# A change to a kernel

A Trainium2 kernel in raw Bass. Each change is traced through the code before it is run; then its result is given, and at the end why.

## The inputs

From the reference program:

~~~python
D_MODEL = 1024
BATCH = 1
SEQ = 512
DEPTH = 1
D_MIX = D_MODEL
D_POOL = D_MIX // 2
POOL_WINDOWS = (2, 4, 8, 16)
N_POOL_GROUPS = len(POOL_WINDOWS)
POOL_GROUP = D_POOL // N_POOL_GROUPS
D_SSM = D_MIX - D_POOL
SSM_GROUP = 16
N_SSM_GROUPS = D_SSM // SSM_GROUP
SSM_STATE = 64
N_DIR = 2
DT_MIN = 0.001
DT_MAX = 0.1
N_EXPERT_GROUPS = 4
EXPERTS_PER_GROUP = 8
TOP_K_IN_GROUP = 2
D_EXPERT = D_MODEL // 4
D_PLE = 256
RMS_EPS = 1e-6
kernel_name = 'hymba_pool_s5_hmoe_block'
F32 = jnp.float32
~~~

The reference program's inputs, by name, type and shape:

~~~text
x: float32 [1, 512, 1024]
p: float32 [1, 1, 512, 256]
g_mix: float32 [1, 1024]
w_in: float32 [1, 1024, 1024]
pool_w: float32 [1, 4, 128, 128]
pool_scale: float32 [1, 512]
ssm_a_re: float32 [1, 2, 32, 64]
ssm_a_im: float32 [1, 2, 32, 64]
ssm_log_dt: float32 [1, 2, 32]
ssm_b_re: float32 [1, 2, 32, 64, 16]
ssm_b_im: float32 [1, 2, 32, 64, 16]
ssm_c_re: float32 [1, 2, 32, 16, 64]
ssm_c_im: float32 [1, 2, 32, 16, 64]
ssm_d: float32 [1, 512]
glu_w: float32 [1, 512, 512]
glu_b: float32 [1, 512]
w_out: float32 [1, 1024, 1024]
g_ffn: float32 [1, 1024]
router_grp_w: float32 [1, 1024, 4]
router_grp_b: float32 [1, 4]
router_exp_w: float32 [1, 4, 1024, 8]
router_exp_b: float32 [1, 4, 8]
exp_w_gate: float32 [1, 4, 8, 1024, 256]
exp_w_up: float32 [1, 4, 8, 1024, 256]
exp_w_down: float32 [1, 4, 8, 256, 1024]
g_ple: float32 [1, 1024]
ple_gate_w: float32 [1, 1024, 1024]
ple_gate_b: float32 [1, 1024]
ple_proj_w: float32 [1, 256, 1024]
g_final: float32 [1024]
~~~

## The kernel

This version passes the check below. Parts that the changes do not touch are left out, as marked.

~~~python
from contextlib import ExitStack
import concourse.bass as bass
import numpy as np
from concourse import mybir
ALU = mybir.AluOpType
ACT = mybir.ActivationFunctionType
AX = mybir.AxisListType
F32 = mybir.dt.float32
I32 = mybir.dt.int32
P = 128
T = 512
DM = 1024
NT = T // P
KC = DM // P
DP = 512
WINDOWS = (2, 4, 8, 16)
PAD = 8
PW_ = T + 2 * PAD
G = 32
CH = 16
NS = 64
L = 8
NCH = T // L
GB = 8
NB = G // GB
NG = 4
NEG = 8
NE = NG * NEG
DE = 256
DPLE = 256
EPS = 1e-6
CAP = 64
ROUNDS = T // CAP
PIECE = 2048
NPIECE = 22
LOADS = 8
YBUF = 3
XBUF = 2
TWO_PI = 6.283185307179586
PI_LO = 3.1415925
# ... lines 41 to 43 left out
ROUND = 12582912.0
EMPTY = 2 * T
# ... lines 46 to 64 left out
C_ID, C_TRI, C_ONE, C_EDGE, C_NUM, C_LOW, C_PAIR, C_HALF, C_PLACE, C_END = (
    0, 128, 256, 384, 448, 480, 488, 496, 497, 625)
def at(t, parts, off, dims):
    p0, p1 = parts
    width = t.shape[1]
    return bass.AP(t, p0 * width + off, [[width, p1 - p0]] + [list(d) for d in dims])
def dr(a, off, dims):
    return bass.AP(a.tensor, off, [list(d) for d in dims])
def least(eng, sem, value):
    if isinstance(value, int) and value <= 0:
        return
    eng.wait_ge(sem, value)
class Chain:
    def __init__(self, eng, sem):
        self.eng, self.sem, self.n = eng, sem, 0
    def do(self, ins):
        ins.then_inc(self.sem, 1)
        self.n += 1
        return self.n
    def settle(self):
        self.eng.wait_ge(self.sem, self.n)
def build(nc, A, out):
    ctx = ExitStack()
    with ctx:
        def sb(name, width, dt=F32):
            return ctx.enter_context(nc.sbuf_tensor(name, [P, width], dt))
        def sem(name):
            return ctx.enter_context(nc.semaphore(name))
        def scratch(name, shape, dt=F32):
            return nc.dram_tensor(name, shape, dt, kind="Internal").ap()
        ALL = (0, P)
        FWD, BWD = (0, NS), (NS, P)
# ... lines 97 to 101 left out
        zbuf = sb("zbuf", NB * T + 4 * PW_)
        cst = sb("cst", C_END)
        rw = sb("rw", KC * (NG + NE))
        vec = sb("vec", 24 + 20)
# ... lines 106 to 118 left out
        bank = [ctx.enter_context(nc.psum_tensor(f"bank{k}", [P, 512], F32)) for k in range(8)]
        V_MIX, V_FFN, V_PLE, V_POOL, V_D, V_GLU = 0, 8, 36, 24, 28, 32
# ... lines 121 to 123 left out
        R_CW, R_CWN = 0, 4608
        R_U = 9216
        R_BB, R_BBI = R_U + 2048, R_U + 2048 + 528
        R_CL = R_BB + 1056
        R_W = R_CL + 1024
        R_T = R_W + 2048
        R_X = R_T + 4096
        R_CRAW = R_CW
        R_K = R_W
        R_PW = R_T
        R_PC = R_PW + 18 * G
        R_CS, R_CD = R_PC + 27 * G, R_PC + 27 * G + 512
        R_TMP = R_CD + 512
        R_GLU = R_T
        R_Y = R_U
        R_YC = R_X
        R_ZG = R_X + 2048
        R_LAM = R_X
        R_BRAW = R_X + 2560
        assert R_TMP + 1152 <= R_X and R_X + 65 * 64 <= 12 * PIECE
        B_KB, KB = 0, 48
        M_WT, M_XO, M_XN = 0, 0, 0
        M_PT, M_PW = 4096, 4096 + 2 * PW_
        M_XT, M_SG, M_HT, M_Y, M_XG = 0, 2048, 2304, 2560, 4096
        Z_SSM, Z_POOL = 0, NB * T
        Q = {}
# ... lines 150 to 168 left out
        ld_x = [sem(f"ld_x{t}") for t in range(NT)]
        ld_wout0, ld_wout1, ld_glu, ld_ppw, ld_wple, ld_fin = (
            sem(n) for n in ("ld_wout0", "ld_wout1", "ld_glu", "ld_ppw", "ld_wple", "ld_fin"))
        gu_ready = [sem(f"gu_ready{k}") for k in range(LOADS)]
        down_ready = [sem(f"down_ready{k}") for k in range(LOADS)]
        h_stored, h_back = sem("h_stored"), sem("h_back")
        dve_step, pool_step = sem("dve_step"), sem("pool_step")
        ss_done, rms_root, rstd_done, turned_ps, ut_done = (
            sem(n) for n in ("ss_done", "rms_root", "rstd_done", "turned_ps", "ut_done"))
        xn_done, vec_done = sem("xn_done"), sem("vec_done")
        c_ps, c_done, lam_dt, lam_arg, lam_exp, lam_red, lam_sin, lam_done, lam_ps = (
            sem(n) for n in ("c_ps", "c_done", "lam_dt", "lam_arg", "lam_exp", "lam_red", "lam_sin",
                             "lam_done", "lam_ps"))
        ld_gain, kb_done = sem("ld_gain"), sem("kb_done")
        pow_done, pin_done = sem("pow_done"), sem("pin_done")
        win_ps, zs_done, zs_stored = sem("win_ps"), sem("zs_done"), sem("zs_stored")
        u_ready = [sem(f"u_ready{m}") for m in range(NB)]
        w_built, wt_ps, wt_done, e_ps, e_done = (
            sem(n) for n in ("w_built", "wt_ps", "wt_done", "e_ps", "e_done"))
        cw_built, k_ps, k_done, k_stored, toep_ready, tu_done = (
            sem(n) for n in ("cw_built", "k_ps", "k_done", "k_stored", "toep_ready", "tu_done"))
        zp_ps, zp_done, diff_done, a_ps, a_done, wo0_ps, wo0_sb, wo0_done = (
            sem(n) for n in ("zp_ps", "zp_done", "diff_done", "a_ps", "a_done", "wo0_ps", "wo0_sb", "wo0_done"))
# ... lines 192 to 207 left out
        ld_pairs = [sem(f"ld_pairs{t}") for t in range(NT)]
        comb, ld_wple1, gate_ps, gate_in, gate_sb, gated, fin_done = (
            sem(n) for n in ("comb", "ld_wple1", "gate_ps", "gate_in", "gate_sb", "gated", "fin_done"))
        stored, half_root = sem("stored"), sem("half_root")
        ident = at(cst, ALL, C_ID, [[1, P]])
        ident32 = at(cst, (0, 32), C_ID, [[1, 32]])
        B_PIN, B_TMP, B_WT = 2, 3, 4
        E_BANK = (6, 6, 6, 4)
        PS_A2, PS_T1, PS_T2 = 0, 4 * G, 6 * G
        K_BANK = (2, 1, 6, 7, 4, 5)
        Y_BANK, A_BANK = (0, 1, 2, 4), (5, 6, 7)
        YT_BANK, G_BANK = (3, 0, 5, 1), (2, 4, 7, 6)
        XO_CUT = (0, 12, 24, 36, 48, 58, NCH)
        ZP_ORDER, M_ORDER = (3, 2, 1, 0), (0, 2, 1, 3)
        def y_split(b):
            return (at(ring, ALL, R_Y + b // 2 * 2 * T + b % 2 * 4 * CH, [[CH, 4], [P, L], [1, CH]]),
                    at(bank[Y_BANK[b]], ALL, 0, [[P, 4], [CH, L], [1, CH]]))
        PP_BANK = (0, 2, 6, 7)
        ROOT3 = tuple(NT + t + 1 for t in range(NT))
        ROOT4 = tuple(2 * NT + t + 1 for t in range(NT))
        def place(p):
            i = p % NPIECE
            return ((ring, i * PIECE) if i < 12 else (big, (i - 12) * PIECE) if i < 16 else
                    (zbuf, (i - 16) * PIECE) if i < 18 else (h, (i - 18) * PIECE) if i < 20 else (ut, (i - 20) * PIECE))
        E_RN, E_SG, E_O = 2 * PIECE, 4 * PIECE, 2 * PIECE
        E_PPW, E_PIN, E_PPT = 10 * PIECE, 11 * PIECE, 11 * PIECE + NT * DPLE
        E_WPLE = (8 * PIECE, 0)
        O_SLOT = 9 * PIECE
        M_GF, M_BP = 4096, 5120
# ... lines 237 to 242 left out
        def vcol(c):
            return at(vec, ALL, c, [[1, 1]])
        def lam(k):
            return at(ring, (0, G), R_LAM + k * P, [[1, P]])
        def most(eng):
            return eng.value_load(at(flag, (0, 1), 0, [[1, 1]]), min_val=0, max_val=T)
        def load_piece(eng, e, k, to, done):
            w = (wg_d, wu_d, wd_d)[k]
            eng.dma_start(at(to[0], ALL, to[1], [[1, PIECE]]),
                          w[e].rearrange("(p j) f -> p (j f)", p=P)).then_inc(done, 16)
        def weights(eng, p):
            e, k = p // 3, p % 3
            load_piece(eng, e, k, place(p), gu_ready[e % LOADS] if k < 2 else down_ready[e % LOADS])
        @block.sync
        def _(sp):
# ... lines 258 to 260 left out
            sp.dma_start(at(big, ALL, 0, [[DP, KC], [1, DP]]),
                         dr(A["w_in"], DP, [[KC * DM, P], [DM, KC], [1, DP]])).then_inc(ld_win0, 16)
            for n, name in enumerate(("ssm_b_re", "ssm_b_im")):
                for d in range(2):
# ... lines 265 to 272 left out
            for n, name in enumerate(("pool_scale", "ssm_d", "glu_b")):
                sp.dma_start(at(vrow, (4 * n, 4 * n + 4), 0, [[1, P]]),
                             dr(A[name], 0, [[P, 4], [1, P]])).then_inc(ld_vec, 16)
            sp.dma_start(at(vec, ALL, V_FFN, [[1, KC]]), dr(A["g_ffn"], 0, [[KC, P], [1, KC]])).then_inc(ld_vec, 16)
            sp.dma_start(at(vrow, (12, 20), 0, [[1, P]]), dr(A["g_ple"], 0, [[P, KC], [1, P]])).then_inc(ld_vec, 16)
            sp.dma_start(at(big, ALL, KC * DP, [[DP, KC], [1, DP]]),
                         dr(A["w_in"], 0, [[KC * DM, P], [DM, KC], [1, DP]])).then_inc(ld_win1, 16)
            sp.wait_ge(turned_ps, 1)
            sp.dma_start(at(moe, ALL, M_PW, [[P, 4], [1, P]]),
# ... lines 282 to 292 left out
            for m in range(NB):
                sp.wait_ge(zs_done, m + 1)
                for g in range(GB):
                    sp.dma_start(dr(z_d, (m * GB + g) * NCH, [[G * NCH, CH], [CH * G * NCH, L], [1, NCH]]),
# ... lines 297 to 299 left out
                sp.dma_start(at(ring, ALL, R_U + m * T, [[1, T]]),
                             dr(z_d, m * T, [[G * NCH, P], [1, T]])).then_inc(u_ready[m], 16)
            sp.wait_ge(k_ps, 6)
            sp.dma_start(at(big, ALL, 0, [[DM, 4], [1, DM]]),
# ... lines 304 to 314 left out
            for s in range(L):
                sp.dma_start(at(ring, (CH * s, CH * s + CH), R_T, [[P, G], [1, P]]),
                             dr(k_d, (L - 1 - s) * CH, [[15 * CH, CH], [CH * 15 * CH, G], [1, P]])
                             ).then_inc(toep_ready, 16)
            sp.wait_ge(zp_ps, NB)
            sp.dma_start(at(big, ALL, 4 * DM, [[DM, 4], [1, DM]]),
                         dr(A["w_out"], 4 * P * DM, [[DM, P], [P * DM, 4], [1, DM]])).then_inc(ld_wout1, 16)
            sp.wait_ge(tu_done, 1)
            sp.dma_start(at(ring, ALL, R_GLU, [[DP, 4], [1, DP]]),
                         dr(A["glu_w"], 0, [[DP, P], [P * DP, 4], [1, DP]])).then_inc(ld_glu, 16)
            sp.wait_ge(y_ps, NB)
            for p in range(4):
# ... lines 327 to 368 left out
            def load_gate(half, done):
                sp.dma_start(at(ring, ALL, E_WPLE[half], [[512, KC], [1, 512]]),
                             dr(A["ple_gate_w"], half * 512, [[DM, P], [P * DM, KC], [1, 512]])).then_inc(done, 16)
# ... lines 372 to 396 left out
        def _(act):
            def copy(o, i, signal):
                act.activation(o, i, ACT.Copy).then_inc(signal, 1)
            def mean_root(src, junk, ss, t, done):
                act.activation(junk, src, ACT.Square, accum_out=at(small, ALL, ss + t, [[1, 1]])).then_inc(done, 1)
            def warm(k, function=ACT.Sqrt):
                act.activation(at(small, ALL, S_WARM + k, [[1, 1]]), at(small, ALL, S_EPS, [[1, 1]]), function)
            def take(j, gain):
                act.activation(at(ut, ALL, j * T, [[1, T]]), bank[j][:, :], ACT.Copy, scale=vcol(gain + j)
                               ).then_inc(ut_done, 1)
            act.dma_start(at(vec, ALL, V_MIX, [[1, KC]]), dr(A["g_mix"], 0, [[KC, P], [1, KC]])).then_inc(ld_gain, 16)
            for n, name in enumerate(("ssm_a_re", "ssm_a_im")):
                act.dma_start(at(ring, (0, G), R_LAM + n * P, [[NS, 2], [1, NS]]),
                              dr(A[name], 0, [[NS, G], [G * NS, 2], [1, NS]])).then_inc(ld_small, 16)
            for d in range(2):
                act.dma_start(at(ring, (0, G), R_LAM + 2 * P + d, [[1, 1]]),
                              dr(A["ssm_log_dt"], d * G, [[1, G], [1, 1]])).then_inc(ld_small, 16)
            act.wait_ge(eps_set, 1)
            warm(0, ACT.Sqrt)
# ... lines 416 to 423 left out
                           ACT.Exp).then_inc(lam_dt, 1)
            act.wait_ge(lam_arg, 1)
            act.activation(lam(4), lam(3), ACT.Exp).then_inc(lam_exp, 1)
            warm(1, ACT.Sin)
            act.wait_ge(lam_red, 1)
            act.activation(lam(8), lam(7), ACT.Sin).then_inc(lam_sin, 1)
            act.activation(lam(9), lam(7), ACT.Sin, scale=0.5).then_inc(lam_sin, 1)
            act.wait_ge(turned_ps, 1)
            act.wait_ge(ld_gain, 16)
            for j in range(0, KC, 2):
                take(j, V_MIX)
            def zs_out(m):
                act.wait_ge(win_ps, m + 1)
                copy(at(zbuf, ALL, Z_SSM + m * T, [[1, NCH], [NCH, L]]),
                     at(bank[m % 2], ALL, 0, [[L, NCH], [1, L]]), zs_done)
            zs_out(0)
            act.wait_ge(pow_done, 1)
            for ri in range(2):
                pw = R_PW + ri * 9 * G
                copy(at(bank[B_PIN], FWD, ri * L * G, [[G, L], [1, G]]),
                     at(ring, FWD, pw + 7 * G, [[-G, L], [1, G]]), pin_done)
                copy(at(bank[B_PIN], BWD, ri * L * G, [[1, L * G]]), at(ring, BWD, pw, [[1, L * G]]), pin_done)
            act.wait_ge(c_ps, 1)
            act.activation(at(ring, ALL, R_CL, [[1, 512]]), bank[4][:, :], ACT.Copy).then_inc(c_done, 1)
            act.activation(at(ring, ALL, R_CL + 512, [[1, 512]]), bank[5][:, :], ACT.Copy, scale=-1.0
                           ).then_inc(c_done, 1)
            act.activation(at(vec, ALL, V_POOL, [[1, 20]]), bank[6][:, 0:20], ACT.Copy).then_inc(vec_done, 1)
            def wt_out(b, hb):
                act.wait_ge(wt_ps, 2 * b + hb + 1)
                if b >= 2:
                    act.wait_ge(e_ps, b - 1)
                for ri in range(2):
                    copy(at(moe, ALL, M_WT + (b % 2) * 2048 + ri * 1024 + hb * 512, [[1, 512]]),
                         bank[B_WT + ri][:, :], wt_done)
            def e_out(b):
                act.wait_ge(e_ps, b + 1)
                src = bank[E_BANK[b]]
                copy(at(ring, FWD, R_X + 64 + b * GB, [[1, GB], [64, NCH]]),
                     at(src, FWD, 0, [[NCH, GB], [1, NCH]]), e_done)
                copy(at(ring, BWD, R_X + 64 * NCH + b * GB, [[1, GB], [-64, NCH]]),
                     at(src, BWD, 0, [[NCH, GB], [1, NCH]]), e_done)
            def zp_out(i):
                act.wait_ge(zp_ps, i + 1)
                copy(at(zbuf, ALL, Z_POOL + ZP_ORDER[i] * PW_ + PAD, [[1, T]]), bank[i % 2][:, :], zp_done)
            def xo_out(c):
                a, b = XO_CUT[c:c + 2]
                act.wait_ge(scan_b, b - 2)
                copy(at(moe, FWD, M_XO + a, [[NCH, 2 * G], [1, b - a]]),
                     at(ring, FWD, R_X + 64 * a, [[1, 2 * G], [64, b - a]]), xo_fwd)
                if b < NCH:
                    copy(at(moe, BWD, M_XO + NCH - b, [[NCH, 2 * G], [1, b - a]]),
                         at(ring, BWD, R_X + 64 * (b - 1), [[1, 2 * G], [-64, b - a]]), xo_bwd)
            zs_out(1)
# ... lines 477 to 499 left out
            def a_out(i):
                m = ZP_ORDER[i]
                act.wait_ge(a_ps, i + 1)
                act.activation(at(ut, ALL, m * T, [[1, T]]), bank[A_BANK[i % 3]][:, :], ACT.Copy, scale=vcol(V_POOL + m)
                               ).then_inc(a_done, 1)
# ... lines 505 to 510 left out
            def wo0_out(n):
                act.wait_ge(wo0_ps, n + 1)
                least(act, wo0_done, n - 1)
                copy(at(moe, ALL, M_PT + (n % 2) * 512, [[1, 512]]), bank[A_BANK[n % 3]][:, :], wo0_sb)
# ... lines 515 to 553 left out
            def silu(e):
                act.wait_ge(gu_ps, e + 1)
                least(act, hg_sb, 2 * e)
                act.activation(at(moe, (0, CAP), M_SG, [[1, DE]]), at(bank[1 + e % 2], (0, CAP), 0, [[1, DE]]),
                               ACT.Silu).then_inc(sg_sb, 1)
            def y_out(e):
                act.wait_ge(dn_ps, e + 1)
                least(act, ys_stored[e % YBUF], e // YBUF * 16)
                copy(at(moe, ALL, M_Y + e % YBUF * 512, [[1, 512]]), bank[4 + e % 2][:, :], dn_sb)
# ... lines 563 to 587 left out
            def root(ss, rs, junk, t, count):
                mean_root(at(h, ALL, t * DM, [[1, DM]]), at(ring, ALL, junk + t * DM, [[1, DM]]), ss, t, ss_done)
                act.wait_ge(ss_done, NT + count)
                act.activation(at(small, ALL, rs + t, [[1, 1]]), at(small, ALL, ss + t, [[1, 1]]), ACT.Sqrt,
                               bias=at(small, ALL, S_EPS, [[1, 1]]), scale=1.0 / DM).then_inc(rms_root, 1)
            def sigmoid(n):
                act.wait_ge(gate_in, n + 1)
                sg = at(ring, ALL, E_SG + n * 512, [[1, 512]])
                act.activation(sg, sg, ACT.Sigmoid).then_inc(gate_sb, 1)
            def norm3(t):
                act.wait_ge(comb, 4 * (t + 1))
                root(S_SS3, S_RS3, E_RN, t, ROOT3[t])
            def norm4(t):
                act.wait_ge(gated, 2 * (t + 1))
                root(S_SS4, S_RS4, E_SG, t, ROOT4[t])
            def square_half(n, col):
                act.wait_ge(gated, n + 1)
                act.activation(at(ring, ALL, E_SG + n * 512, [[1, 512]]), at(h, ALL, n * 512, [[1, 512]]), ACT.Square,
                               accum_out=at(small, ALL, col, [[1, 1]])).then_inc(ss_done, 1)
            for t in range(NT - 1):
                norm3(t)
# ... lines 609 to 625 left out
        def _(dve):
            own = Chain(dve, dve_step)
            def tt(o, a, b, op):
                return dve.tensor_tensor(o, a, b, op)
            def seq(ins):
                own.do(ins)
                own.settle()
            def inverse(col, n, count):
                dve.wait_ge(rms_root, count)
                o = at(small, ALL, col, [[1, n]])
                dve.reciprocal(o, o).then_inc(rstd_done, 1)
                dve.wait_ge(rstd_done, count)
            def normalise(dst, base, t, col):
                return dve.tensor_scalar(at(dst, ALL, base + t * DM, [[1, P], [P, KC]]),
                                         at(h, ALL, t * DM, [[KC, P], [1, KC]]),
                                         at(small, ALL, col + t, [[1, 1]]), None, ALU.mult)
            dve.memset(at(small, ALL, S_EPS, [[1, 1]]), EPS).then_inc(eps_set, 1)
            for t in range(NT):
                inverse(S_RS + t, 1, t + 1)
                normalise(moe, M_XN, t, S_RS).then_inc(xn_done, 1)
            gdn = [[NS, 2], [1, NS]]
            are, aim, dt = lam(0), lam(1), at(ring, (0, G), R_LAM + 2 * P + 2, [[1, 2], [0, NS]])
            def lam3(k):
                return at(ring, (0, G), R_LAM + k * P, gdn)
            dve.wait_ge(lam_dt, 1)
            tt(lam3(3), lam3(0), dt, ALU.mult).then_inc(lam_arg, 1)
            seq(tt(lam3(5), lam3(1), dt, ALU.mult))
            seq(dve.tensor_scalar(lam(6), lam(5), 1.0 / TWO_PI, ROUND, ALU.mult, ALU.add))
            seq(dve.tensor_scalar(lam(6), lam(6), ROUND, None, ALU.subtract))
            seq(dve.scalar_tensor_tensor(lam(5), lam(6), -TP1, lam(5), ALU.mult, ALU.add))
            seq(dve.scalar_tensor_tensor(lam(5), lam(6), -TP2, lam(5), ALU.mult, ALU.add))
            seq(dve.scalar_tensor_tensor(lam(5), lam(6), -TP3, lam(5), ALU.mult, ALU.add))
            dve.tensor_scalar(lam(7), lam(5), PI_LO, -PI_LO, ALU.min, ALU.max).then_inc(lam_red, 1)
            dve.wait_ge(turned_ps, 1)
            dve.wait_ge(ld_gain, 16)
            for j in range(1, KC, 2):
                dve.tensor_scalar(at(ut, ALL, j * T, [[1, T]]), bank[j][:, :], vcol(V_MIX + j), None, ALU.mult
                                  ).then_inc(ut_done, 1)
            seq(tt(lam(10), are, are, ALU.mult))
            seq(tt(lam(11), aim, aim, ALU.mult))
            seq(tt(lam(10), lam(10), lam(11), ALU.add))
            seq(dve.reciprocal(lam(10), lam(10)))
            dve.wait_ge(lam_sin, 2)
            seq(tt(lam(9), lam(9), lam(9), ALU.mult))
            seq(dve.tensor_scalar(lam(9), lam(9), -2.0, 1.0, ALU.mult, ALU.add))
# ... lines 671 to 682 left out
            def grid(off, dims):
                return at(ring, ALL, off, dims)
# ... lines 685 to 726 left out
            def e_out(b):
                dve.wait_ge(e_ps, b + 1)
                src = bank[E_BANK[b] + 1]
                dve.tensor_copy(at(ring, FWD, R_X + 64 + G + b * GB, [[1, GB], [64, NCH]]),
                                at(src, FWD, 0, [[NCH, GB], [1, NCH]])).then_inc(e_done, 1)
                dve.tensor_copy(at(ring, BWD, R_X + 64 * NCH + G + b * GB, [[1, GB], [-64, NCH]]),
                                at(src, BWD, 0, [[NCH, GB], [1, NCH]])).then_inc(e_done, 1)
            dve.wait_ge(pin_done, 4)
            for b in range(NB):
# ... lines 736 to 760 left out
            seq(dve.tensor_copy(at(bank[B_TMP], ALL, PS_A2, [[1, 4 * G]]), at(small, ALL, S_A2, [[1, 4 * G]])))
            dve.wait_ge(win_ps, NB)
            kb = [[KB * G, 2], [KB, G], [1, CH]]
            bb = [[R_BBI - R_BB, 2], [CH, G], [1, CH]]
# ... lines 765 to 778 left out
            def scan_step(n):
                prev, new = R_X + n * 64 + 64, R_X + n * 64 + 128
                tt(t1, a_re2, grid(prev, [[G, 2], [1, G]]), ALU.mult).then_inc(scan_a, 1)
                tt(t2, a_im2, grid(prev, [[G, 2], [1, G]]), ALU.mult).then_inc(scan_a, 1)
                dve.wait_ge(scan_a, n * 3 + 1)
                tt(grid(new, [[1, 2 * G]]), grid(new, [[1, 2 * G]]), at(lanes, ALL, PS_T1, [[1, 2 * G]]),
                   ALU.add).then_inc(scan_a, 1)
                dve.wait_ge(scan_a, n * 3 + 3)
                tt(grid(new, [[G, 2], [1, G]]), grid(new, [[G, 2], [1, G]]),
                   at(lanes, ALL, PS_T2 + G, [[-G, 2], [1, G]]), ALU.add).then_inc(scan_b, 1)
                dve.wait_ge(scan_b, n + 1)
# ... lines 790 to 801 left out
            for m in range(NB):
                dve.wait_ge(gate_done, m + 1)
                tt(at(ut, ALL, (4 + m) * T, [[1, L], [L, NCH]]), at(ring, ALL, R_ZG + m * T, [[NCH, L], [1, NCH]]),
                   at(ring, ALL, R_YC + m * T, [[NCH, L], [1, NCH]]), ALU.mult).then_inc(cat_done, 1)
            def residual(t):
                for n in (2 * t, 2 * t + 1):
                    dve.wait_ge(wo1_ps, n + 1)
                    hv = at(h, ALL, n * 512, [[1, 512]])
                    tt(hv, bank[n][:, :], hv, ALU.add).then_inc(h_done, 1)
            def norm(t):
                inverse(S_RS2 + t, 1, NT + 1 + t)
                normalise(zbuf, 0, t, S_RS2).then_inc(v_done, 1)
            def turned(t, count, gain, signal):
                dve.wait_ge(turned_ps, count)
                for n in range(2):
                    tt(at(ut, ALL, 4 * n * T + t * P, [[T, 4], [1, P]]), at(bank[2 * t + n], ALL, 0, [[P, 4], [1, P]]),
                       at(vec, ALL, gain + 4 * n, [[1, 4], [0, P]]), ALU.mult).then_inc(signal, 1)
            def logits(t):
                dve.wait_ge(log_ps, t + 1)
                tt_l = at(logit, ALL, t * 36, [[1, 36]])
                dve.tensor_copy(tt_l, bank[2 * t][:, 0:36]).then_inc(logit_sb, 1)
# ... lines 823 to 838 left out
            def qv(name, dims, off=0):
                return at(ut, ALL, Q[name] + off, dims)
            def cv(off, dims):
                return at(cst, ALL, off, dims)
            def peak(o, i, op=ALU.max):
                seq(dve.tensor_reduce(o, i, AX.X, op))
# ... lines 845 to 858 left out
            def first_best(src, best, a, b, hot):
                peak(qv(best, one), qv(src, eight))
                seq(tt(qv(a, eight), qv(src, eight), qv(best, [[1, NT], [0, NEG]]), ALU.is_equal))
                seq(tt(qv(a, eight), qv(a, eight), cv(C_LOW, [[0, NT], [1, NEG]]), ALU.mult))
                peak(qv(b, one), qv(a, eight))
                seq(tt(qv(hot, eight), qv(a, eight), qv(b, [[1, NT], [0, NEG]]), ALU.is_equal))
# ... lines 865 to 898 left out
            def tokens(o, table, done):
                dve.tensor_scalar(o, table, 1, None, ALU.logical_shift_right).then_inc(done, 1)
            def half_rows(o, table, done):
                dve.tensor_scalar(o, table, 2.0, cv(C_HALF, [[1, 1]]), ALU.mult, ALU.add).then_inc(done, 1)
# ... lines 903 to 907 left out
            def x_out(k, signal):
                for n in range(2):
                    tt(at(moe, ALL, M_XT + k * DM + n * 512, [[P, 4], [1, P]]), at(bank[n * 6], ALL, 0, [[P, 4], [1, P]]),
                       at(vec, ALL, V_FFN + 4 * n, [[1, 4], [0, P]]), ALU.mult).then_inc(signal, 1)
            def hidden(src, signal):
                for j in range(2):
                    tt(at(vrow, (j * CAP, j * CAP + CAP), 0, [[1, P]]), at(moe, (0, CAP), M_SG + j, [[2, P]]),
                       at(src, (CAP, P), j, [[2, P]]), ALU.mult).then_inc(signal, 1)
            def x_step(q):
                dve.wait_ge(xT_ps, q + 1)
                least(dve, gu_ps, 2 * q - 2)
                x_out(q % 2, xT_sb)
            def step(e):
                dve.wait_ge(sg_sb, e + 1)
                least(dve, hT_ps, e)
                hidden(bank[1 + e % 2], hg_sb)
                dve.wait_ge(hT_ps, e + 1)
                least(dve, dn_ps, e - 1)
                dve.tensor_copy(at(moe, ALL, M_HT + (e % 2) * P, [[1, P]]), bank[3][:, 0:P]).then_inc(hT_sb, 1)
                if e % 2 == 0 and e + 2 < NE:
                    x_step(e // 2 + 1)
# ... lines 929 to 968 left out
            def combine(t):
                dve.wait_ge(ld_pairs[t], 16)
                if t == 0:
                    dve.wait_ge(h_back, 16)
                for n in range(2):
                    hv = at(h, ALL, t * DM + n * 512, [[1, 512]])
                    for k, col in enumerate((S_W1, S_W2)):
                        dve.scalar_tensor_tensor(hv, at(big, ALL, t * 2 * DM + k * DM + n * 512, [[1, 512]]),
                                                 at(small, ALL, col + t, [[1, 1]]), hv, ALU.mult, ALU.add
                                                 ).then_inc(comb, 1)
                        if k == 0:
                            dve.wait_ge(comb, 4 * t + 2 * n + 1)
            def turned_g_ple(t):
                for n in range(2):
                    dve.wait_ge(turned_ps, 1 + NT + 2 * t + n + 1)
                    tt(at(ut, ALL, 4 * n * T + t * P, [[T, 4], [1, P]]), at(bank[2 * t + n], ALL, 0, [[P, 4], [1, P]]),
                       at(vec, ALL, V_PLE + 4 * n, [[1, 4], [0, P]]), ALU.mult).then_inc(ut_done, 1)
            def gate(n):
                dve.wait_ge(gate_ps, n + 1)
                dve.scalar_tensor_tensor(at(ring, ALL, E_SG + n * 512, [[1, 512]]), bank[n][:, :],
                                         at(small, ALL, S_RS3 + n // 2, [[1, 1]]), at(moe, ALL, M_BP + n % 2 * 512, [[1, 512]]),
                                         ALU.mult, ALU.add).then_inc(gate_in, 1)
            def gated_sum(n):
                sg, hv = at(ring, ALL, E_SG + n * 512, [[1, 512]]), at(h, ALL, n * 512, [[1, 512]])
                dve.wait_ge(gate_sb, n + 1)
                seq(tt(sg, sg, at(zbuf, ALL, n * 512, [[1, 512]]), ALU.mult))
                tt(hv, hv, sg, ALU.add).then_inc(gated, 1)
            def scaled(t, col, width):
                return dve.scalar_tensor_tensor(at(ring, ALL, E_O + t * DM + col, [[1, width]]),
                                                at(h, ALL, t * DM + col, [[1, width]]), at(small, ALL, S_RS4 + t, [[1, 1]]),
                                                at(moe, ALL, M_GF + col, [[1, width]]), ALU.mult, ALU.mult)
            def final(t):
                inverse(S_RS4 + t, 1, NT + ROOT4[t])
                scaled(t, 0, DM).then_inc(fin_done, 1)
# ... lines 1003 to 1031 left out
        def _(pool):
            own = Chain(pool, pool_step)
            def seq(ins):
                own.do(ins)
                own.settle()
# ... lines 1037 to 1043 left out
            def grid(off, dims):
                return at(ring, ALL, off, dims)
            pool.wait_ge(c_done, 2)
            cl, cn = grid(R_CL, [[1, 512]]), grid(R_CL + 512, [[1, 512]])
            own.do(pool.tensor_tensor(grid(R_CS, [[1, 512]]), cn, cl, ALU.add))
# ... lines 1049 to 1074 left out
            for step, i in enumerate(ZP_ORDER):
                w = WINDOWS[i]
                pool.wait_ge(zp_done, step + 1)
                z = Z_POOL + i * PW_
                src, base, n, k = zbuf, z, 1, 0
# ... lines 1080 to 1115 left out
            pairs = pairs_d
            def rows_in(k, index, done):
                pool.indirect_dma_start(at(moe, ALL, M_XG + k * DM, [[1, DM]]), None, v_d,
                                        bass.IndirectOffsetOnAxis(ap=index, axis=0),
                                        bounds_check=T - 1, oob_is_err=False).then_inc(done, 16)
            def rows_out(k, index, done):
                pool.indirect_dma_start(pairs, bass.IndirectOffsetOnAxis(ap=index, axis=0),
                                        at(moe, ALL, M_Y + k * 512, [[1, 512]]), None,
                                        bounds_check=4 * T - 1, oob_is_err=False).then_inc(done, 16)
            def gather(q):
                least(pool, xT_ps, q - XBUF + 1)
                least(pool, xg_ready[q % XBUF], q // XBUF * 16)
                rows_in(q % XBUF, gidx_all[:, q:q + 1], xg_ready[q % XBUF])
            def scatter(e):
                pool.wait_ge(dn_sb, e + 1)
                least(pool, ys_stored[e % YBUF], e // YBUF * 16)
                rows_out(e % YBUF, sidx_all[:, e:e + 1], ys_stored[e % YBUF])
# ... lines 1133 to 1138 left out
            for k in range(YBUF):
                pool.wait_ge(ys_stored[k], 16 * len(range(k, NE, YBUF)))
            def note(k):
                return pool.tensor_tensor(at(fill, (0, 1), 4 + k, [[1, 1]]), at(fill, (0, 1), 0, [[1, 1]]),
                                          at(fill, (0, 1), 1, [[1, 1]]), ALU.add)
# ... lines 1144 to 1175 left out
                seq(pool.tensor_tensor(sg, sg, at(zbuf, ALL, n * 512, [[1, 512]]), ALU.mult))
                pool.tensor_tensor(hv, hv, sg, ALU.add).then_inc(gated, 1)
        @block.tensor
        def _(pe):
            def mm(o, a, b, start, stop, loose=False):
                return pe.matmul(o, a, b, start=start, stop=stop, skip_group_check=loose)
            def rv(off, n, parts=ALL):
                return at(ring, parts, off, [[1, n]])
            def win(m, dst, col, between=None):
                order = (1, 3, 5, 7, 0, 2, 4, 6)
                for j in order:
                    if between and j == order[4]:
                        between()
                    last = mm(bank[dst][:, :], at(big, ALL, col + j * DP + m * P, [[1, P]]),
                              at(ut, ALL, j * T, [[1, T]]), j == order[0], j == order[-1])
                return last
            pe.wait_ge(ld_c, 16)
            for t in range(NT):
                pe.wait_ge(xn_done, t + 1)
                for j in range(KC):
                    last = pe.transpose(bank[j][:, t * P:(t + 1) * P], at(moe, ALL, M_XN + t * DM + j * P, [[1, P]]),
                                        ident)
            last.then_inc(turned_ps, 1)
            pe.wait_ge(ut_done, KC)
            pe.wait_ge(ld_win0, 16)
            def lam_turned():
                pe.wait_ge(lam_done, 1)
                for k, src in enumerate((12, 13, 14, 15)):
                    last = pe.transpose(bank[7][:, k * G:(k + 1) * G], lam(src), ident32)
                last.then_inc(lam_ps, 1)
            win(0, 0, 0, lam_turned).then_inc(win_ps, 1)
            pe.wait_ge(ld_craw, 64)
            pe.wait_ge(ld_vec, 80)
            for ri in range(2):
                for m in range(NB):
                    pe.transpose(bank[4 + ri][:, m * P:(m + 1) * P], rv(R_CRAW + ri * 512 + m * P, P), ident)
            pe.transpose(bank[6][:, 0:20], at(vrow, (0, 20), 0, [[1, P]]), at(cst, (0, 20), C_ID, [[1, 20]])
                         ).then_inc(c_ps, 1)
            def z_ssm(m, between=None):
                least(pe, zs_done, m - 1)
                win(m, m % 2, 0, between).then_inc(win_ps, 1)
            def z_pool(i, between=None):
                pe.wait_ge(ld_win1, 16)
                if i < 2:
                    pe.wait_ge(zs_done, i + 3)
                else:
                    pe.wait_ge(zp_done, i - 1)
                if i == 3:
                    pe.wait_ge(k_done, 2)
                win(ZP_ORDER[i], i % 2, KC * DP, between).then_inc(zp_ps, 1)
            def end_states(b):
                pe.wait_ge(wt_done, 4 * (b + 1))
                pe.wait_ge(u_ready[b], 16)
                least(pe, e_done, min(4 * b, 8))
                if b == 3:
                    pe.wait_ge(wt_done, 4 * NB)
                for ri in range(2):
                    for g in range(GB):
                        last = mm(bank[E_BANK[b] + ri][:, g * NCH:(g + 1) * NCH],
                                  at(moe, ALL, M_WT + (b % 2) * 2048 + ri * 1024 + g * P, [[1, P]]),
                                  rv(R_U + (b * GB + g) * NCH, NCH), True, True)
                last.then_inc(e_ps, 1)
            def w_rows(b, hb):
                pe.wait_ge(w_built, 2 * b + hb + 1)
                least(pe, wt_done, 2 * (2 * b + hb))
                for ri in range(2):
                    for g in range(4 * hb, 4 * hb + 4):
                        last = pe.transpose(bank[B_WT + ri][:, (g % 4) * P:(g % 4 + 1) * P],
                                            rv(R_W + ri * 1024 + g * P, P), ident)
                last.then_inc(wt_ps, 1)
            z_ssm(1)
            pe.wait_ge(c_done, 2)
            pe.wait_ge(vec_done, 1)
            z_ssm(2, lambda: w_rows(0, 0))
            w_rows(0, 1)
            z_ssm(3, lambda: w_rows(1, 0))
            w_rows(1, 1)
            end_states(0)
            w_rows(2, 0)
            z_pool(0, lambda: w_rows(2, 1))
            end_states(1)
            w_rows(3, 0)
# ... lines 1258 to 1263 left out
            pe.wait_ge(kb_done, 1)
            pe.wait_ge(zp_done, 2)
            for pos in range(16):
                dst, col = bank[K_BANK[pos // 3]], pos % 3 * 9 * CH
# ... lines 1268 to 1276 left out
            def pool_out(i):
                m = ZP_ORDER[i]
                pe.wait_ge(diff_done, i + 1)
                least(pe, a_done, i - 2)
                mm(bank[A_BANK[i % 3]][:, :], at(moe, ALL, M_PW + m * P, [[1, P]]),
                   at(zbuf, ALL, Z_POOL + m * PW_ + PAD, [[1, T]]), True, True).then_inc(a_ps, 1)
            def wout(n, dst, chunks):
                t, half = n // 2, n % 2
                for c in chunks:
                    if n == 0 and c >= 4:
                        pe.wait_ge(cat_done, c - 3)
                    last = mm(bank[dst][:, :], at(ut, ALL, c * T + t * P, [[1, P]]),
                              at(big, ALL, c * DM + half * 512, [[1, 512]]), c == chunks[0], c == chunks[-1])
                return last
            def wout0(n):
                least(pe, wo0_sb, n - 2)
                wout(n, A_BANK[n % 3], range(4)).then_inc(wo0_ps, 1)
# ... lines 1294 to 1301 left out
            pe.wait_ge(toep_ready, 16 * L)
            pe.wait_ge(zp_done, 4)
            def chunk_rows(b, hh):
                return bank[Y_BANK[b]][hh * NS:(hh + 1) * NS, :]
# ... lines 1306 to 1312 left out
            def y_rows(b):
                for k in range(4):
                    for ri, c_off in enumerate((R_CW, R_CWN)):
                        for hh in range(2):
                            g = 16 * hh + 4 * b + k
                            last = mm(chunk_rows(b, hh)[:, k * P:(k + 1) * P],
                                      at(moe, ALL, M_XO + ri * 2048 + g * NCH, [[1, NCH]]),
                                      rv(c_off + g * 9 * CH + CH, P), False, k == 3 and ri == 1, True)
                last.then_inc(y_ps, 1)
            def y_turned(m):
                hh, half = m // 2, m % 2
                pe.wait_ge(y_even, half + 1)
                pe.wait_ge(y_odd, half + 1)
                parts = (hh * NS, (hh + 1) * NS)
                for s in range(L):
                    last = pe.transpose(bank[YT_BANK[m]][:, s * NCH:(s + 1) * NCH],
                                        at(ring, parts, R_Y + half * 2 * T + s * P, [[1, P]]),
                                        at(cst, parts, C_ID + hh * NS, [[1, NS]]))
                last.then_inc(yt_ps, 1)
            pe.wait_ge(xo_fwd, len(XO_CUT) - 1)
            pe.wait_ge(xo_bwd, len(XO_CUT) - 1)
            for b in range(NB):
                y_rows(b)
# ... lines 1336 to 1349 left out
                last.then_inc(glu_ps, 1)
            pe.wait_ge(ld_wout1, 16)
            def turned(src, base, ready, t):
                pe.wait_ge(ready, t + 1)
                for j in range(KC):
                    last = pe.transpose(bank[2 * t + j // 4][:, (j % 4) * P:(j % 4 + 1) * P],
                                        at(src, ALL, base + t * DM + j * P, [[1, P]]), ident)
                last.then_inc(turned_ps, 1)
            def logits(t):
                pe.wait_ge(ut_done, KC + 2 * (t + 1))
                dst = bank[2 * t][:, 0:36]
                for j in range(KC):
                    mm(dst, at(ut, ALL, j * T + t * P, [[1, P]]), at(rw, ALL, j * 36, [[1, 36]]), j == 0, False)
                mm(dst, at(cst, (0, 1), C_ONE, [[1, P]]), at(rbias, (0, 1), 0, [[1, 36]]), False, True
                   ).then_inc(log_ps, 1)
            for t in range(NT):
                if t == NT - 1:
                    turned(zbuf, 0, v_done, 0)
                for n in (2 * t, 2 * t + 1):
# ... lines 1369 to 1373 left out
            def rank():
                pe.wait_ge(mask_done, 1)
                mm(bank[7][:, 0:NT * NE], at(cst, ALL, C_TRI, [[1, P]]), at(ut, ALL, Q["MS"], [[1, NT * NE]]),
                   True, False, True)
                mm(bank[7][:, 0:(NT + 1) * NE], at(cst, ALL, C_ONE, [[1, P]]),
                   at(ut, ALL, Q["px"], [[1, (NT + 1) * NE]]), False, True, True).then_inc(rank_ps, 1)
            def table():
                pe.wait_ge(place_done, 1)
                for n in range(2 * NT):
                    last = mm(bank[6][:, 0:NE], at(ut, ALL, Q["oh"] + n * P, [[1, P]]),
                              at(ut, ALL, Q["rh"] + n * NE, [[1, NE]]), n == 0, n == 2 * NT - 1)
                last.then_inc(tbl_ps, 1)
            pe.wait_ge(logit_sb, NT)
            def proj(n):
                t, half = n // 2, n % 2
                least(pe, pp_done, n - 3)
                for j in range(2):
                    last = mm(bank[PP_BANK[n % 4]][:, :], rv(E_PPT + j * T + t * P, P),
                              rv(E_PPW + j * DM + half * 512, 512), j == 0, j == 1)
                last.then_inc(pp_ps, 1)
            rank()
            table()
            def x_rows(k):
                for j in range(KC):
                    last = pe.transpose(bank[j // 4 * 6][:, (j % 4) * P:(j % 4 + 1) * P],
                                        at(moe, ALL, M_XG + k * DM + j * P, [[1, P]]), ident)
                return last
            def gate_up(k, odd, gate_w, up_w, dst):
                for j in range(KC):
                    for n, w in enumerate((gate_w, up_w)):
                        last = mm(bank[dst][n * CAP:(n + 1) * CAP, 0:DE],
                                  at(moe, ALL, M_XT + k * DM + j * P + odd * CAP, [[1, CAP]]),
                                  at(w[0], ALL, w[1] + j * DE, [[1, DE]]), j == 0, j == KC - 1)
                return last
            def h_rows():
                return pe.transpose(bank[3][:, 0:P], vrow[:, :], ident)
            def down(k, w, dst):
                for j in range(2):
                    for n in range(2):
                        last = mm(bank[dst][n * CAP:(n + 1) * CAP, :], at(moe, ALL, M_HT + k * P + j * CAP, [[1, CAP]]),
                                  at(w[0], ALL, w[1] + j * DM + n * 512, [[1, 512]]), j == 0, j == 1)
                return last
            def x_step(q):
                pe.wait_ge(xg_ready[q % XBUF], (q // XBUF + 1) * 16)
                least(pe, xT_sb, 2 * q)
                x_rows(q % XBUF).then_inc(xT_ps, 1)
            def gu_step(e):
                pe.wait_ge(xT_sb, e // 2 * 2 + 2)
                pe.wait_ge(gu_ready[e % LOADS], (e // LOADS + 1) * 32)
                least(pe, hg_sb, 2 * (e - 1))
                gate_up(e // 2 % 2, e % 2, place(3 * e), place(3 * e + 1), 1 + e % 2).then_inc(gu_ps, 1)
            def h_step(e):
                pe.wait_ge(hg_sb, 2 * e + 2)
                least(pe, hT_sb, e)
                h_rows().then_inc(hT_ps, 1)
            def down_step(e):
                pe.wait_ge(hT_sb, e + 1)
                pe.wait_ge(down_ready[e % LOADS], (e // LOADS + 1) * 16)
                least(pe, dn_sb, e - 1)
                down(e % 2, place(3 * e + 2), 4 + e % 2).then_inc(dn_ps, 1)
# ... lines 1434 to 1473 left out
            def gate(n):
                t, half = n // 2, n % 2
                for j in range(KC):
                    last = mm(bank[n][:, :], at(ut, ALL, j * T + t * P, [[1, P]]), rv(E_WPLE[half] + j * 512, 512),
                              j == 0, j == KC - 1)
                last.then_inc(gate_ps, 1)
            def turned_h(t):
                for n in range(2):
                    pe.wait_ge(comb, 4 * t + 2 * n + 2)
                    for j in range(4 * n, 4 * n + 4):
                        last = pe.transpose(bank[2 * t + n][:, (j % 4) * P:(j % 4 + 1) * P],
                                            at(h, ALL, t * DM + j * P, [[1, P]]), ident)
                    last.then_inc(turned_ps, 1)
            turned_h(0)
            pe.wait_ge(ld_wple, 16)
            for t in range(NT):
                pe.wait_ge(ut_done, KC + 2 * NT + 2 * (t + 1))
                gate(2 * t)
                if t + 1 < NT:
                    turned_h(t + 1)
                pe.wait_ge(ld_wple1, 16)
                gate(2 * t + 1)
_INS = ["x", "p", "g_mix", "w_in", "pool_w", "pool_scale", "ssm_a_re", "ssm_a_im", "ssm_log_dt", "ssm_b_re",
        "ssm_b_im", "ssm_c_re", "ssm_c_im", "ssm_d", "glu_w", "glu_b", "w_out", "g_ffn", "router_grp_w",
        "router_grp_b", "router_exp_w", "router_exp_b", "exp_w_gate", "exp_w_up", "exp_w_down", "g_ple",
        "ple_gate_w", "ple_gate_b", "ple_proj_w", "g_final"]
def kernel(**inputs):
# ... lines 1501 to 1506 left out
    for name, value in given.items():
        a = np.ascontiguousarray(value)
        arrays[f"in_{name}_dram"] = a
        aps[name] = nc.dram_tensor(f"in_{name}_dram", a.shape, mybir.dt.from_np(a.dtype), kind="ExternalInput").ap()
    out = nc.dram_tensor("out_0_dram", (1, T, DM), F32, kind="ExternalOutput").ap()
# ... lines 1512 to 1515 left out
~~~

## The check

Each version is built for the chip and then run in the instruction-level simulator with its race detector on. The run must end, and the outputs must be finite and agree with the reference within bounds. A version can fail by a data race, a semaphore race, a deadlock, NaN or inf, wrong values, a read of memory that it has not written, or a refusal by the build. The simulator fills memory that was never written with NaN and refuses most reads of bytes that still belong to an earlier tile.

## Change 1, to the kernel above

~~~diff
--- before.py
+++ after.py
@@ -175,7 +175,7 @@
         dve_step, pool_step = sem("dve_step"), sem("pool_step")
         ss_done, rms_root, rstd_done, turned_ps, ut_done = (
             sem(n) for n in ("ss_done", "rms_root", "rstd_done", "turned_ps", "ut_done"))
-        xn_done, vec_done = sem("xn_done"), sem("vec_done")
+        xn_done, ux_done = sem("xn_done"), sem("ux_done")
         c_ps, c_done, lam_dt, lam_arg, lam_exp, lam_red, lam_sin, lam_done, lam_ps = (
             sem(n) for n in ("c_ps", "c_done", "lam_dt", "lam_arg", "lam_exp", "lam_red", "lam_sin",
                              "lam_done", "lam_ps"))
@@ -214,7 +214,9 @@
         B_PIN, B_TMP, B_WT = 2, 3, 4
         E_BANK = (6, 6, 6, 4)
         PS_A2, PS_T1, PS_T2 = 0, 4 * G, 6 * G
-        K_BANK = (2, 1, 6, 7, 4, 5)
+        K_BANK = (2, 0, 6, 7, 4, 5)
+        X_DVE, X_ACT = (1, 7), (0, 2, 3, 4, 5, 6)
+        UT0 = len(X_DVE)
         Y_BANK, A_BANK = (0, 1, 2, 4), (5, 6, 7)
         YT_BANK, G_BANK = (3, 0, 5, 1), (2, 4, 7, 6)
         XO_CUT = (0, 12, 24, 36, 48, 58, NCH)
@@ -403,7 +405,7 @@
                 act.activation(at(small, ALL, S_WARM + k, [[1, 1]]), at(small, ALL, S_EPS, [[1, 1]]), function)
             def take(j, gain):
                 act.activation(at(ut, ALL, j * T, [[1, T]]), bank[j][:, :], ACT.Copy, scale=vcol(gain + j)
-                               ).then_inc(ut_done, 1)
+                               ).then_inc(ux_done, 1)
             act.dma_start(at(vec, ALL, V_MIX, [[1, KC]]), dr(A["g_mix"], 0, [[KC, P], [1, KC]])).then_inc(ld_gain, 16)
             for n, name in enumerate(("ssm_a_re", "ssm_a_im")):
                 act.dma_start(at(ring, (0, G), R_LAM + n * P, [[NS, 2], [1, NS]]),
@@ -430,12 +432,12 @@
             act.activation(lam(9), lam(7), ACT.Sin, scale=0.5).then_inc(lam_sin, 1)
             act.wait_ge(turned_ps, 1)
             act.wait_ge(ld_gain, 16)
-            for j in range(0, KC, 2):
+            for j in X_ACT:
                 take(j, V_MIX)
             def zs_out(m):
                 act.wait_ge(win_ps, m + 1)
                 copy(at(zbuf, ALL, Z_SSM + m * T, [[1, NCH], [NCH, L]]),
-                     at(bank[m % 2], ALL, 0, [[L, NCH], [1, L]]), zs_done)
+                     at(bank[(m + 1) % 2], ALL, 0, [[L, NCH], [1, L]]), zs_done)
             zs_out(0)
             act.wait_ge(pow_done, 1)
             for ri in range(2):
@@ -447,7 +449,7 @@
             act.activation(at(ring, ALL, R_CL, [[1, 512]]), bank[4][:, :], ACT.Copy).then_inc(c_done, 1)
             act.activation(at(ring, ALL, R_CL + 512, [[1, 512]]), bank[5][:, :], ACT.Copy, scale=-1.0
                            ).then_inc(c_done, 1)
-            act.activation(at(vec, ALL, V_POOL, [[1, 20]]), bank[6][:, 0:20], ACT.Copy).then_inc(vec_done, 1)
+            act.activation(at(vec, ALL, V_POOL, [[1, 20]]), bank[6][:, 0:20], ACT.Copy).then_inc(c_done, 1)
             def wt_out(b, hb):
                 act.wait_ge(wt_ps, 2 * b + hb + 1)
                 if b >= 2:
@@ -464,7 +466,7 @@
                      at(src, BWD, 0, [[NCH, GB], [1, NCH]]), e_done)
             def zp_out(i):
                 act.wait_ge(zp_ps, i + 1)
-                copy(at(zbuf, ALL, Z_POOL + ZP_ORDER[i] * PW_ + PAD, [[1, T]]), bank[i % 2][:, :], zp_done)
+                copy(at(zbuf, ALL, Z_POOL + ZP_ORDER[i] * PW_ + PAD, [[1, T]]), bank[(i + 1) % 2][:, :], zp_done)
             def xo_out(c):
                 a, b = XO_CUT[c:c + 2]
                 act.wait_ge(scan_b, b - 2)
@@ -658,7 +660,7 @@
             dve.tensor_scalar(lam(7), lam(5), PI_LO, -PI_LO, ALU.min, ALU.max).then_inc(lam_red, 1)
             dve.wait_ge(turned_ps, 1)
             dve.wait_ge(ld_gain, 16)
-            for j in range(1, KC, 2):
+            for j in X_DVE:
                 dve.tensor_scalar(at(ut, ALL, j * T, [[1, T]]), bank[j][:, :], vcol(V_MIX + j), None, ALU.mult
                                   ).then_inc(ut_done, 1)
             seq(tt(lam(10), are, are, ALU.mult))
@@ -1182,8 +1184,12 @@
             def rv(off, n, parts=ALL):
                 return at(ring, parts, off, [[1, n]])
             def win(m, dst, col, between=None):
-                order = (1, 3, 5, 7, 0, 2, 4, 6)
+                order = (1, 0, 7, 2, 3, 4, 5, 6)
                 for j in order:
+                    if m == 0 and col == 0 and j in X_DVE:
+                        pe.wait_ge(ut_done, X_DVE.index(j) + 1)
+                    if m == 0 and col == 0 and j in X_ACT:
+                        pe.wait_ge(ux_done, X_ACT.index(j) + 1)
                     if between and j == order[4]:
                         between()
                     last = mm(bank[dst][:, :], at(big, ALL, col + j * DP + m * P, [[1, P]]),
@@ -1196,14 +1202,13 @@
                     last = pe.transpose(bank[j][:, t * P:(t + 1) * P], at(moe, ALL, M_XN + t * DM + j * P, [[1, P]]),
                                         ident)
             last.then_inc(turned_ps, 1)
-            pe.wait_ge(ut_done, KC)
             pe.wait_ge(ld_win0, 16)
             def lam_turned():
                 pe.wait_ge(lam_done, 1)
                 for k, src in enumerate((12, 13, 14, 15)):
                     last = pe.transpose(bank[7][:, k * G:(k + 1) * G], lam(src), ident32)
                 last.then_inc(lam_ps, 1)
-            win(0, 0, 0, lam_turned).then_inc(win_ps, 1)
+            win(0, 1, 0, lam_turned).then_inc(win_ps, 1)
             pe.wait_ge(ld_craw, 64)
             pe.wait_ge(ld_vec, 80)
             for ri in range(2):
@@ -1213,7 +1218,7 @@
                          ).then_inc(c_ps, 1)
             def z_ssm(m, between=None):
                 least(pe, zs_done, m - 1)
-                win(m, m % 2, 0, between).then_inc(win_ps, 1)
+                win(m, (m + 1) % 2, 0, between).then_inc(win_ps, 1)
             def z_pool(i, between=None):
                 pe.wait_ge(ld_win1, 16)
                 if i < 2:
@@ -1222,7 +1227,7 @@
                     pe.wait_ge(zp_done, i - 1)
                 if i == 3:
                     pe.wait_ge(k_done, 2)
-                win(ZP_ORDER[i], i % 2, KC * DP, between).then_inc(zp_ps, 1)
+                win(ZP_ORDER[i], (i + 1) % 2, KC * DP, between).then_inc(zp_ps, 1)
             def end_states(b):
                 pe.wait_ge(wt_done, 4 * (b + 1))
                 pe.wait_ge(u_ready[b], 16)
@@ -1244,8 +1249,7 @@
                                             rv(R_W + ri * 1024 + g * P, P), ident)
                 last.then_inc(wt_ps, 1)
             z_ssm(1)
-            pe.wait_ge(c_done, 2)
-            pe.wait_ge(vec_done, 1)
+            pe.wait_ge(c_done, 3)
             z_ssm(2, lambda: w_rows(0, 0))
             w_rows(0, 1)
             z_ssm(3, lambda: w_rows(1, 0))
@@ -1356,7 +1360,7 @@
                                         at(src, ALL, base + t * DM + j * P, [[1, P]]), ident)
                 last.then_inc(turned_ps, 1)
             def logits(t):
-                pe.wait_ge(ut_done, KC + 2 * (t + 1))
+                pe.wait_ge(ut_done, UT0 + 2 * (t + 1))
                 dst = bank[2 * t][:, 0:36]
                 for j in range(KC):
                     mm(dst, at(ut, ALL, j * T + t * P, [[1, P]]), at(rw, ALL, j * 36, [[1, 36]]), j == 0, False)
@@ -1487,7 +1491,7 @@
             turned_h(0)
             pe.wait_ge(ld_wple, 16)
             for t in range(NT):
-                pe.wait_ge(ut_done, KC + 2 * NT + 2 * (t + 1))
+                pe.wait_ge(ut_done, UT0 + 2 * NT + 2 * (t + 1))
                 gate(2 * t)
                 if t + 1 < NT:
                     turned_h(t + 1)
~~~

### Trace

1. The hunks in order.
 - Semaphore `vec_done` is replaced by `ux_done`.
 - `K_BANK[1]` goes from 1 to 0; `X_DVE`, `X_ACT` and `UT0 = 2` are added.
 - `take` signals `ux_done`, and the ScalarE loop runs over 0, 2, 3, 4, 5, 6.
 - `zs_out` and `zp_out` read bank `(m + 1) % 2` and `(i + 1) % 2`.
 - The third `vec` copy signals `c_done`.
 - The VectorE loop runs over 1, 7.
 - `win` has a new order and waits per operand in the first product; the blanket `ut_done >= KC` goes.
 - `win(0)` writes bank 1; `z_ssm` and `z_pool` swap banks 0 and 1.
 - PE waits `c_done >= 3` in place of `c_done >= 2` plus `vec_done`.
 - Two later `ut_done` thresholds use `UT0` in place of `KC`.

2. Coverage of `ut`. The VectorE writes j = 1, 7 and ScalarE writes 0, 2, 3, 4, 5, 6: all eight once. Each region is `j * T`, 512 wide, disjoint. Both loops still sit behind `turned_ps >= 1` and `ld_gain >= 16`, so the banks hold complete transposes and the gain column is loaded.

3. Does the first product read a `ut` slice before it is written? Order is 1, 0, 7, 2, 3, 4, 5, 6.
 - j=1 waits `ut_done >= 1`; the first VectorE increment is j=1.
 - j=0 waits `ux_done >= 1`; ScalarE's first is j=0.
 - j=7 waits `ut_done >= 2`; the second VectorE one.
 - j=2 waits `ux_done >= 2`, j=3 waits 3, j=4 waits 4, j=5 waits 5, j=6 waits 6.
 Each count matches its index. Each semaphore has one incrementing engine in this phase, and the Trainium skill states that VectorE and ScalarE queues are strict FIFO, so a partial count names one definite write. Splitting the semaphore is what makes partial counts meaningful; with a shared one they would not be.

4. Are those waits issued for other calls? The guard is `m == 0 and col == 0`. The `z_ssm` calls use m = 1, 2, 3. `z_pool(3)` has m = 0 but `col` = `KC * DP` = 4096. Both follow `win(0)` on PE, which has already waited for all eight slices.

5. Can PE overwrite a bank still being read? `win(0)` writes bank 1. Its first matmul waits `ut_done >= 1`, the completion of the VectorE read of bank 1. ScalarE meanwhile reads banks 0, 2 to 6 and VectorE reads 7, which are different banks. The skill's PSUM page flags two engines on one bank and quadrant only, so these are clear.

6. `lam_turned` writes bank 7 inside `win(0)`. `order[4]` is 3, and the wait for j=7 came two trips earlier, so the bank 7 read is complete. The wait for j=3 precedes `between()`, so `ux_done >= 3` also precedes `lam_ps`. No cycle appears: the VectorE takes and the ScalarE sines precede the remaining `lam` work without needing PE's product; the `lam_done` line itself is left out.

7. Bank 3 changed reader from VectorE to ScalarE, while VectorE writes it as `B_TMP`. Could that write meet ScalarE's take of bank 3? The printed copy into `bank[B_TMP]` comes after `dve.wait_ge(pin_done, 4)`. Those increments come from ScalarE copies after all takes in its FIFO, so the read is finished. Left-out VectorE lines may use bank 3 earlier; if they follow `lam_ps`, step 6 already orders take 3 before them. Bank 2 is written by ScalarE itself, as `B_PIN`, after its own take and `pow_done`.

8. Bank 5 likewise moved to ScalarE. PE next writes banks 4, 5 and 6 with the `c_ps` transposes, after `win(0)`, thus after `ux_done >= 6`. All three reads are complete.

9. Banks 0 and 1 by hand.
 - `z_ssm(1)` writes bank 0; its take finished at `ux_done >= 1`.
 - `z_ssm(2)` writes bank 1 after `zs_done >= 1`; `zs_out(0)` reads bank 1.
 - `z_ssm(3)` writes bank 0 after `zs_done >= 2`; `zs_out(1)` reads bank 0.
 - `z_pool(0)` writes bank 1 after `zs_done >= 3`; `zs_out(2)` reads bank 1.
 - `z_pool(1)` writes bank 0 after `zs_done >= 4`.
 - `z_pool(2)` writes bank 1 after `zp_done >= 1`; `zp_out(0)` reads bank 1.
 - `z_pool(3)` writes bank 0 after `zp_done >= 2` and `k_done >= 2`.
 Writers and readers agree throughout.

10. K banks. The K phase waits `zp_done >= 2`, so banks 1 and 0 have been emptied before `K_BANK[1]` = 0 is filled. `z_pool(2)` uses bank 1, now absent from `K_BANK`. `z_pool(3)` shares bank 0 with the second K group, and `k_done >= 2` is the wait that covers it. The swap is thus consistent. The K evacuation lines are left out; the printed writer goes through the name `K_BANK`. `Y_BANK` 0 and 1 follow `zp_done >= 4` and `toep_ready`, so both are free.

11. `c_done`: three ScalarE increments in FIFO order. Pool's wait for 2 still means the two `R_CL` copies. PE's wait for 3 includes the `vec` copy, so bank 6 is free for `E_BANK[0]`. `a_out` reads `V_POOL` after `a_ps`, which follows that PE wait, so the removed semaphore's ordering is kept. No printed line still names `vec_done`.

12. Later `ut_done` counts. Base 2 after the takes. `turned` adds 2 per tile: `logits(0)` waits 4, `logits(3)` waits 10. `turned_g_ple` adds 2 per tile: the gate waits 12 for t=0 and 18 for t=3, where 2 + 8 + 8 = 18. Every threshold is reachable and exact, none too early. Any other wait on `ut_done` or `vec_done` would be in left-out lines and cannot be judged.

13. The accumulation group: start at `order[0]` = 1, stop at `order[-1]` = 6, each j once. The transposes inside go to bank 7 or 4/5, not to the group's bank, so no zero region of the group is cleared.

14. Weighing. No fault follows from the printed lines. The riskiest access is `win(0)` writing bank 1 while other takes run; `pe.wait_ge(ut_done, X_DVE.index(j) + 1)` closes it. Next is VectorE's use of bank 3 after ScalarE's take, closed in print by `pin_done`. The remaining doubt is in unseen lines. The forecast is a pass.

Verdict before the run: it passes the check (chance of passing: 87 in 100).

### Result

The version passed the check. It also gave the right result on a Trainium2 chip.

## Why change 1 passed

A near version failed with a data race:

~~~text
PsumBankConflict: PSUM bank conflict (core 0): PE WRITE(bank7) and the earlier Activation READ(bank7) both use PSUM bank 7, partitions 0-31, and nothing orders them: the earlier instruction is Activation instruction #25 and engine PE is only synchronized with Activation instructions through #22.
Prior Instruction I-437 : ACT Activation out=[dt.float32@ut_set+3584:[[4096, 128], [1, 512]]] in=[dt.float32@bank7_set:[[512, 128], [1, 512]], 0, dt.float32@vec_set+7:[[44, 128], [1, 1]], 0] func=ActivationFunctionType.Copy  update:S[ux_done]++1
[cut]
~~~

From that version to this one:

~~~diff
--- before.py
+++ after.py
@@ -216,5 +216,5 @@
         PS_A2, PS_T1, PS_T2 = 0, 4 * G, 6 * G
         K_BANK = (2, 0, 6, 7, 4, 5)
-        X_DVE, X_ACT = (1, 3), (0, 2, 4, 5, 6, 7)
+        X_DVE, X_ACT = (1, 7), (0, 2, 3, 4, 5, 6)
         UT0 = len(X_DVE)
         Y_BANK, A_BANK = (0, 1, 2, 4), (5, 6, 7)
@@ -1185,5 +1185,5 @@
                 return at(ring, parts, off, [[1, n]])
             def win(m, dst, col, between=None):
-                order = (1, 0, 3, 2, 4, 5, 6, 7)
+                order = (1, 0, 7, 2, 3, 4, 5, 6)
                 for j in order:
                     if m == 0 and col == 0 and j in X_DVE:
~~~

The place that could most easily have broken is bank 7. `lam_turned` writes it in the middle of the first product, just before the matmul of `order[4]`, while the takes may still be running.

The blanket `pe.wait_ge(ut_done, KC)` used to cover every bank. Now only the waits of `order[0]` to `order[4]` precede `between()`.

In this version the order begins 1, 0, 7, 2, 3. The VectorE reads bank 7 as its second take, so `pe.wait_ge(ut_done, X_DVE.index(j) + 1)` asks for 2 before the transposes.

In the near version `X_ACT` was (0, 2, 4, 5, 6, 7) and the order began 1, 0, 3, 2, 4. The last ScalarE wait before `between()` was `ux_done >= 3`, the take of bank 4. Bank 7 was ScalarE's sixth take. The message agrees: PE was synchronized through #22, and the bank 7 read is #25, three takes later. The cut message does not print the PE instruction; it is likely a transpose in `lam_turned`.

The rule is that engines sharing a PSUM bank and quadrant must be ordered. Both the message and the Trainium skill's PSUM page give it. This version also gave the right result on the chip; the near version on a chip is not run.

The trace in hindsight. The forecast was right. Step 6 decided the case: `order[4]` is 3, the wait for j=7 is at index 2, and `ux_done >= 3` is the take of bank 3; all recount. Step 14 ranks the bank 1 write and the bank 3 write above the bank 7 write, which is where the near version failed.

Left-out lines carried parts of steps 6 (`lam_done`), 7 (earlier VectorE use of bank 3), 10 (the K evacuation and `k_done`) and 12 (the calls of `turned` that pass `ut_done`). The simulator pass shows no race or hang there in this version.

To carry over. When one wait for all operands is split into waits per operand, check any work placed between the operands as well: the bank it writes must have had its last read covered by a wait that PE has already passed.
